# A change to a kernel

A Trainium2 kernel in Tile. Each change is traced through the code before it is run; then its result is given, and at the end why.

## The inputs

From the reference program:

~~~python
D_MODEL = 1024
BATCH = 1
SEQ = 512
DEPTH = 2
N_MIXERS = 2
N_Q_HEADS = 8
N_KV_HEADS = 2
HEAD_DIM = D_MODEL // N_Q_HEADS
Q_PER_KV = N_Q_HEADS // N_KV_HEADS
ROT_DIM = HEAD_DIM // 4
ROPE_THETA = 500000.0
WINDOW = 128
BLOCK = 128
D_RNN = 3 * D_MODEL // 2
N_RNN_BLOCKS = 16
RNN_BLOCK_W = D_RNN // N_RNN_BLOCKS
CONV_W = 4
CONV_LEFT = 2
LRU_C = 8.0
D_FF = 4 * D_MODEL
DN_ALPHA = (2.0 * DEPTH) ** 0.25
DN_BETA = (8.0 * DEPTH) ** -0.25
LN_EPS = 1e-5
ADA_INIT = 0.5
N_ATTN_LAYERS = (DEPTH + N_MIXERS - 1) // N_MIXERS
N_RNN_LAYERS = DEPTH // N_MIXERS
kernel_name = "hybrid_swa_rglru_adaln_deepnorm_encoder"
_drawn_inputs = setup_inputs
def setup_inputs(seed: int = 0) -> dict:
    key = jax.random.key(seed)
    ks = jax.random.split(key, 24)
    nrm = lambda k, shape, s: jax.random.normal(k, shape, jnp.float32) * s
    u = jax.random.uniform(ks[17], (N_RNN_LAYERS, 2, D_RNN), jnp.float32, 0.9, 0.999)
    s_lam = u ** (1.0 / LRU_C)
    lam = jnp.log(s_lam) - jnp.log1p(-s_lam)
    return {
        "x": nrm(ks[0], (BATCH, SEQ, D_MODEL), 1.0),
        "c": nrm(ks[1], (BATCH, D_MODEL), 1.0),
        "ada_w": nrm(ks[2], (DEPTH, 2, D_MODEL, 3 * D_MODEL), ADA_INIT * D_MODEL ** -0.5),
        "ada_b": nrm(ks[3], (DEPTH, 2, 3 * D_MODEL), 0.01),
        "ln_g": 1.0 + nrm(ks[4], (DEPTH, 2, D_MODEL), 0.02),
        "ln_b": nrm(ks[5], (DEPTH, 2, D_MODEL), 0.02),
        "attn_w_in": nrm(ks[6], (N_ATTN_LAYERS, D_MODEL, (N_Q_HEADS + 2 * N_KV_HEADS) * HEAD_DIM), D_MODEL ** -0.5),
        "attn_w_out": nrm(ks[7], (N_ATTN_LAYERS, N_Q_HEADS * HEAD_DIM, D_MODEL), DN_BETA * (N_Q_HEADS * HEAD_DIM) ** -0.5),
        "attn_sinks": nrm(ks[8], (N_ATTN_LAYERS, N_Q_HEADS), 1.0),
        "rnn_w_in": nrm(ks[9], (N_RNN_LAYERS, D_MODEL, 2 * D_RNN), D_MODEL ** -0.5),
        "rnn_conv_w": nrm(ks[10], (N_RNN_LAYERS, CONV_W, D_RNN), CONV_W ** -0.5),
        "rnn_conv_b": nrm(ks[11], (N_RNN_LAYERS, D_RNN), 0.01),
        "rnn_w_a": nrm(ks[12], (N_RNN_LAYERS, 2, N_RNN_BLOCKS, RNN_BLOCK_W, RNN_BLOCK_W), RNN_BLOCK_W ** -0.5),
        "rnn_b_a": nrm(ks[13], (N_RNN_LAYERS, 2, D_RNN), 0.01),
        "rnn_w_x": nrm(ks[14], (N_RNN_LAYERS, 2, N_RNN_BLOCKS, RNN_BLOCK_W, RNN_BLOCK_W), RNN_BLOCK_W ** -0.5),
        "rnn_b_x": nrm(ks[15], (N_RNN_LAYERS, 2, D_RNN), 0.01),
        "rnn_lam": lam,
        "rnn_w_out": nrm(ks[16], (N_RNN_LAYERS, D_RNN, D_MODEL), DN_BETA * D_RNN ** -0.5),
        "mlp_w1": nrm(ks[18], (DEPTH, D_MODEL, D_FF), D_MODEL ** -0.5),
        "mlp_w2": nrm(ks[19], (DEPTH, D_FF, D_MODEL), DN_BETA * D_FF ** -0.5),
    }
def setup_inputs(seed=0):
    import zlib
    import numpy as np
    out = dict(_drawn_inputs(seed))
    spreads = {}
    factors = {'attn_sinks': 8.0, 'rnn_conv_b': 3.113, 'rnn_b_a': 64.0, 'rnn_b_x': 30.086}
    for name, (base, spread) in spreads.items():
        noise = np.random.default_rng([zlib.crc32(name.encode()), seed]).standard_normal(out[name].shape)
        drawn = base * np.exp(spread * noise) if base else spread * noise
        out[name] = __import__('jax').numpy.asarray(drawn.astype(out[name].dtype))
    for name, factor in factors.items():
        out[name] = (out[name] * factor).astype(out[name].dtype)
    return out
~~~

## The kernel

This version passes the check below. Parts that the changes do not touch are left out, as marked.

~~~python
import math
from contextlib import ExitStack
import numpy as np
import concourse.bass as bass
import concourse.tile as tile
from concourse import mybir
F32 = mybir.dt.float32
F32R = mybir.dt.float32r
AF = mybir.ActivationFunctionType
ALU = mybir.AluOpType
D = 1024
S = 512
KT = 8
TB = 4
NH = 8
D_RNN = 1536
D_FF = 4096
BW = 96
ALPHA = 4.0 ** 0.25
EPS = 1e-5
QSCALE = 128 ** -0.5
THETA = 500000.0
N_WQ = 8
N_ATTN = N_WQ + 2 + 3 + 8
N_MLP = 64
U_ATTN = 0
U_MLP0 = U_ATTN + N_ATTN
U_RNN = U_MLP0 + N_MLP
N_RNN = 24 + 8 + 12
U_MLP1 = U_RNN + N_RNN
N_UNITS = U_MLP1 + N_MLP
def rnn_perm():
    perm = []
    for g in range(4):
        for j in range(3):
            b = 4 * g + j
            perm += list(range(b * BW, b * BW + BW))
            lo = (4 * g + 3) * BW + 32 * j
            perm += list(range(lo, lo + 32))
    return np.array(perm)
# ... lines 41 to 56 left out
def pack(inp):
# ... lines 58 to 72 left out
    W = np.zeros((N_UNITS, 128, 1024), x.dtype)
# ... lines 74 to 82 left out
    def mtile(w, m):
        return w.reshape(-1, 128, w.shape[1])[:, :, m * 128 : (m + 1) * 128].transpose(1, 0, 2).reshape(128, -1)
    def kpair(w, k, fh):
        return (
            w[k * 128 : (k + 2) * 128, fh * 512 : (fh + 1) * 512].reshape(2, 128, 512).transpose(1, 0, 2).reshape(128, 1024)
        )
# ... lines 89 to 105 left out
    ga, gx = f["rnn_w_a"][0], f["rnn_w_x"][0]
    for i, s in enumerate(rnn_schedule()):
        u = U_RNN + i
        if s[0] == "xr":
            W[u] = mtile(wx, 3 * s[1] + s[2])
        elif s[0] == "gate":
            W[u] = mtile(wg, 3 * s[1] + s[2])
        elif s[0] == "g":
            g, d = s[1], s[2]
            for kind, w in ((0, ga), (1, gx)):
                for j in range(4):
                    o = (kind * 4 + j) * BW
                    W[u, :BW, o : o + BW] = w[d, 4 * g + j]
        else:
            _, c, fh, kp = s
            W[u] = kpair(wo, c * 6 + 2 * kp, fh)
    out["W"] = W
    cols = [f["rnn_conv_w"][0][j][perm].reshape(12, 128).T for j in range(4)]
    cols.append(f["rnn_conv_b"][0][perm].reshape(12, 128).T)
    cols += [f["rnn_lam"][0][d][perm].reshape(12, 128).T for d in range(2)]
    out["rcols"] = np.ascontiguousarray(np.stack(cols, 1))
    gb = np.zeros((128, 4, 16), x.dtype)
    for d in range(2):
        gb[:BW, 2 * d] = f["rnn_b_a"][0][d].reshape(16, BW).T
        gb[:BW, 2 * d + 1] = f["rnn_b_x"][0][d].reshape(16, BW).T
    out["gb"] = gb
    out["sinks"] = np.ascontiguousarray(np.broadcast_to(f["attn_sinks"][0], (128, NH)))
    inv = (THETA ** (-np.arange(0, 32, 2, dtype=np.float64) / 32)).astype(np.float32)
    ang = (np.arange(S, dtype=np.float32)[:, None] * inv[None]).astype(np.float64)
    cs, sn = np.cos(ang).T, np.sin(ang).T
    out["rope"] = np.stack([np.concatenate([cs, cs]), np.concatenate([-sn, sn])], 1).astype(np.float32)
    q, kk = np.arange(128)[:, None], np.arange(384)[None]
    out["mask"] = np.where((kk >= q) & (kk <= q + 256), 0.0, -1e30).astype(np.float32)
    out["ident"] = np.eye(128, dtype=np.float32)
    return out
class Kernel:
    def __init__(self, nc, tc, I, O, ctx):
        self.nc, self.tc, self.I, self.O = nc, tc, I, O
        self.sb = ctx.enter_context(tc.tile_pool(name="sb", bufs=1))
        self.sm = ctx.enter_context(tc.tile_pool(name="sm", bufs=3))
        self.pp = ctx.enter_context(tc.tile_pool(name="pp", bufs=8, space=bass.MemoryType.PSUM))
        self.dr = ctx.enter_context(tc.tile_pool(name="dr", bufs=1, space=bass.MemoryType.DRAM))
        t = self.region
        self.NW, self.NR = 6, 4
        self.w = [t(f"w{i}", 2048) for i in range(self.NW)]
        self.raw = [t(f"raw{i}", 1024) for i in range(self.NR)]
        self.ht = t("ht", 8192)
        self.hid = [t(f"hid{i}", 512) for i in range(16)]
        self.xb = [t(f"xb{i}", 1024) for i in range(TB)]
        self.rows = [t(f"row{i}", 1024) for i in range(5)]
        self.ex = [t(f"ex{i}", 512) for i in range(17)]
        self.ident = t("ident", 128)
        self.free_w = list(range(self.NW))
        self.free_r = list(range(self.NR))
        self.unit_slot, self.unit_raw = {}, {}
        self.next_dma = self.next_conv = 0
        self.limit = N_UNITS
        self.bgq = []
        self.n_conv = 0
        self.modes = ["AV"]
        self.banned = None
    def region(self, name, n):
        return self.sb.tile([128, n], F32, tag=name, name=name)
    def renew(self, kind, idx):
        n = {"hid": 512, "xb": 1024, "ex": 512, "w": 2048}[kind]
        for i in idx:
            getattr(self, kind)[i] = self.region(f"{kind}{i}", n)
    def small(self, tag, n=4):
        return self.sm.tile([128, n], F32, tag=tag, name=tag)
    def ps(self):
        return self.pp.tile([128, 512], F32, tag="ps", name="ps")
    def unit_cols(self, u):
        if u < N_WQ and u % 2 == 1:
            return 128, 768
        if U_RNN <= u < U_MLP1 and self.rseq[u - U_RNN][0] == "g":
            return BW, 768
        return 128, 1024
    def dma_unit(self):
        u = self.next_dma
        if u >= self.limit or not self.free_r:
            return False
        r = self.free_r.pop(0)
        self.unit_raw[u] = r
        p, n = self.unit_cols(u)
        self.nc.sync.dma_start(out=self.raw[r][:p, :n], in_=self.I["W"][u, :p, :n])
        self.next_dma += 1
        return True
    def conv_unit(self):
        u = self.next_conv
        if u >= self.next_dma or not self.free_w:
            return False
        r = self.unit_raw[u]
        s = self.free_w.pop(0)
        self.unit_slot[u] = s
        p, n = self.unit_cols(u)
        src = self.raw[r][:p, :n]
        hi = self.w[s][:p, :n].bitcast(F32R)
        lo = self.w[s][:p, 1024 : 1024 + n].bitcast(F32R)
        mode = self.modes[self.n_conv % len(self.modes)]
        if mode[0] == "A":
            self.nc.scalar.copy(out=hi, in_=src)
        elif mode[0] == "V":
            self.nc.vector.tensor_copy(out=hi, in_=src)
        else:
            self.nc.gpsimd.tensor_scalar(out=hi, in0=src, scalar1=1.0, scalar2=None, op0=ALU.mult)
        eng = self.nc.vector if mode[1] == "V" else self.nc.gpsimd
        eng.tensor_tensor(out=lo, in0=src, in1=hi.bitcast(F32), op=ALU.subtract)
        self.free_r.append(r)
        self.next_conv += 1
        self.n_conv += 1
        return True
    def prep(self, last, ahead=2):
        while self.next_conv <= min(last + ahead, self.limit - 1):
            while self.next_dma <= self.next_conv:
                assert self.dma_unit()
            if not self.conv_unit():
                break
        assert self.next_conv > last or last >= self.limit
        while self.next_dma < self.limit and self.next_dma <= last + ahead + self.NR and len(self.free_r) > self.keep_raw:
            self.dma_unit()
    keep_raw = 0
    def done(self, u):
        s = self.unit_slot.pop(u)
        if s != self.banned:
            self.free_w.append(s)
    def W(self, u, a, b, p=128):
        t = self.w[self.unit_slot[u]]
        return t[:p, a:b].bitcast(F32R), t[:p, 1024 + a : 1024 + b].bitcast(F32R)
    def mm3(self, out, l, r, start, stop):
        mm = self.nc.tensor.matmul
        (lh, ll), (rh, rl) = l, r
        mm(out, lhsT=lh, rhs=rh, start=start, stop=False, skip_group_check=True)
        mm(out, lhsT=lh, rhs=rl, start=False, stop=False, skip_group_check=True)
        mm(out, lhsT=ll, rhs=rh, start=False, stop=stop, skip_group_check=True)
    def split(self, src, hi, lo, f32=None):
        self.nc.scalar.copy(out=hi, in_=src)
        self.nc.vector.tensor_tensor(out=lo, in0=src, in1=hi.bitcast(F32), op=ALU.subtract)
    def HT(self, k, lo=0, hi=512):
        a = k * 512
        return self.ht[:, a + lo : a + hi].bitcast(F32R), self.ht[:, 4096 + a + lo : 4096 + a + hi].bitcast(F32R)
    def HID(self, k, lo=0, hi=512):
        return self.hid[2 * k][:, lo:hi].bitcast(F32R), self.hid[2 * k + 1][:, lo:hi].bitcast(F32R)
    def bg(self, n=1):
        for _ in range(n):
            if self.bgq:
                self.bgq.pop(0)()
    def flush_bg(self):
        while self.bgq:
            self.bg()
    def gemv_tasks(self, idx, part, acc, dst, sink_row=None, red=None):
        nc = self.nc
        state = {}
        def load(k):
            def f():
                if k < KT:
                    assert self.free_r
                    r = self.free_r.pop(0)
                    state[k] = r
                    nc.sync.dma_start(
                        out=self.raw[r][:, :], in_=self.I["adaw"][idx, k * 128 : (k + 1) * 128, part * D : (part + 1) * D]
                    )
                if k == 0:
                    nc.gpsimd.memset(acc, 0.0)
                    nc.sync.dma_start(out=acc[0:1, :], in_=self.I["adab"][idx : idx + 1, part * D : (part + 1) * D])
                if k > 0:
                    r = state.pop(k - 1)
                    nc.vector.scalar_tensor_tensor(
                        out=acc, in0=self.raw[r][:, :], scalar=self.sc[:, k - 1 : k], in1=acc, op0=ALU.mult, op1=ALU.add
                    )
                    self.free_r.append(r)
            return f
        def reduce():
            for h in range(2):
                c = slice(h * 512, h * 512 + 512)
                t = dst[:, c] if dst is not None else red[h][:, :]
                nc.gpsimd.partition_all_reduce(t, acc[:, c], 128, bass.bass_isa.ReduceOp.add)
                if sink_row is not None:
                    nc.sync.dma_start(out=self.mods[sink_row : sink_row + 1, c], in_=t[0:1, :])
        return [load(k) for k in range(KT + 1)] + [reduce]
    def load_ln_rows(self, i):
        nc = self.nc
        nc.sync.dma_start(out=self.rows[1][:, :], in_=self.I["lng"][i].partition_broadcast(128))
        nc.sync.dma_start(out=self.rows[2][:, :], in_=self.I["lnb"][i].partition_broadcast(128))
    def mod_rows(self, tmp):
        v = self.nc.vector
        r = self.rows
        v.scalar_tensor_tensor(out=tmp, in0=r[3][:, :], scalar=1.0, in1=r[2][:, :], op0=ALU.add, op1=ALU.mult)
        v.tensor_tensor(out=r[4][:, :], in0=r[4][:, :], in1=tmp, op=ALU.add)
        v.scalar_tensor_tensor(out=r[3][:, :], in0=r[3][:, :], scalar=1.0, in1=r[1][:, :], op0=ALU.add, op1=ALU.mult)
    def evac(self, t, fh, psum, first, final):
        nc = self.nc
        c0 = fh * 512
        xs = self.xb[t][:, c0 : c0 + 512]
        tmp = self.ex[14 + (t & 1)][:, :] if final else self.ex[1 + 2 * (t & 1)][:, :]
        nc.vector.scalar_tensor_tensor(
            out=tmp, in0=self.rows[0][:, c0 : c0 + 512], scalar=1.0, in1=psum[:, :], op0=ALU.add, op1=ALU.mult
        )
        if first:
            nc.vector.scalar_tensor_tensor(out=xs, in0=xs, scalar=ALPHA, in1=tmp, op0=ALU.mult, op1=ALU.add)
        elif final:
            nc.vector.tensor_tensor(out=xs, in0=xs, in1=tmp, op=ALU.add)
        else:
            nc.gpsimd.tensor_tensor(out=xs, in0=xs, in1=tmp, op=ALU.add)
        if final:
            if fh == 0:
                self.st[t] = self.small(f"st{t}", 12)
            nc.vector.bn_stats(out=self.st[t][:, fh * 6 : fh * 6 + 6], in_=xs)
    def ln_block(self, t, last=False):
        nc = self.nc
        v = nc.vector
        xs = self.xb[t][:, :]
        mv = self.small("mv", 8)
        v.bn_aggr(out=mv[:, 0:2], in_=self.st[t][:, :].rearrange("p (a b) -> p a b", a=2))
        nc.scalar.activation(out=mv[:, 2:3], in_=mv[:, 1:2], func=AF.Sqrt, bias=self.eps[:, 0:1])
        v.tensor_scalar(out=mv[:, 3:4], in0=mv[:, 1:2], scalar1=EPS, scalar2=None, op0=ALU.add)
        v.reciprocal(out=mv[:, 4:5], in_=mv[:, 2:3])
        v.scalar_tensor_tensor(out=mv[:, 5:6], in0=mv[:, 4:5], scalar=mv[:, 3:4], in1=mv[:, 4:5], op0=ALU.mult, op1=ALU.mult)
        v.tensor_scalar(out=mv[:, 5:6], in0=mv[:, 5:6], scalar1=-0.5, scalar2=1.5, op0=ALU.mult, op1=ALU.add)
        v.tensor_tensor(out=mv[:, 6:7], in0=mv[:, 4:5], in1=mv[:, 5:6], op=ALU.mult)
        mu, rstd = mv[:, 0:1], mv[:, 6:7]
        for fh in range(2):
# ... lines 327 to 329 left out
            h = self.ex[4 * (t & 1) + 2 * fh][:, :]
            g, b = (self.rows[1], self.rows[2]) if last else (self.rows[3], self.rows[4])
            v.scalar_tensor_tensor(out=u, in0=xh, scalar=mu, in1=g[:, c], op0=ALU.subtract, op1=ALU.mult)
            v.scalar_tensor_tensor(out=h, in0=u, scalar=rstd, in1=b[:, c], op0=ALU.mult, op1=ALU.add)
            if last:
                nc.sync.dma_start(out=self.O[t * 128 : t * 128 + 128, c], in_=h)
                continue
            pt = self.ps()
# ... lines 338 to 349 left out
    def warm_sqrt(self):
        s = self.small("warm", 1)
        self.nc.scalar.activation(out=s, in_=self.eps[:, 0:1], func=AF.Sqrt)
    def m_tiles(self, units, sink, nsplit):
        i = 0
        while i < len(units):
# ... lines 356 to 359 left out
            for half in range(2 if n > 1 else 1):
                lo, hi = (half * 256, half * 256 + 256) if n > 1 else (0, 512)
                for u, p in zip(grp, tiles):
                    for k in range(KT):
                        self.mm3(p[:, lo:hi], self.W(u, k * 128, k * 128 + 128), self.HT(k, lo, hi), k == 0, k == KT - 1)
                    if half == 1 or n == 1:
                        sink(u, p)
                        self.done(u)
# ... lines 368 to 370 left out
    def out_tiles(self, u0, npair, act, sink, t_outer):
        us = [u0 + i for i in range(npair)]
        if not t_outer:
            tiles = [self.ps() for _ in range(TB)]
            for kp in range(npair):
                u = us[kp]
# ... lines 377 to 392 left out
        for t in range(TB):
            p = self.ps()
            for kp in range(npair):
                self.prep(us[kp], ahead=max(0, min(2, us[0] + self.NW - 1 - us[kp])))
                for i in range(2):
                    k = 2 * kp + i
                    self.mm3(
                        p[:, :], act(k, t * 128, t * 128 + 128), self.W(us[kp], i * 512, i * 512 + 512), k == 0, k == 2 * npair - 1
                    )
                if t == TB - 1:
                    self.done(us[kp])
            sink(t, p)
    def setup(self):
        nc, I = self.nc, self.I
        t = self.region
        self.rseq = rnn_schedule()
        self.sc = t("sc", 8)
        self.eps = t("eps", 1)
        self.ones = t("ones", 1)
        self.ab0 = t("ab0", 16)
        self.sinks = t("sinks", 8)
        self.rc = t("rc", 84)
        self.gb = t("gb", 64)
        self.s8 = t("s8", 48)
        self.st = {}
        self.mods = self.dr.tile([4, 1024], F32, tag="mods", name="mods")
        cT, sg = self.small("cT", 8), self.small("sg", 8)
        nc.sync.dma_start(out=cT, in_=I["cT"])
        nc.sync.dma_start(out=self.ab0[:, :], in_=I["ab0"].rearrange("p a b -> p (a b)"))
        nc.gpsimd.memset(self.eps, EPS)
        nc.gpsimd.memset(self.ones, 1.0)
        nc.scalar.activation(out=sg, in_=cT, func=AF.Sigmoid)
        nc.vector.tensor_tensor(out=self.sc[:, :], in0=cT, in1=sg, op=ALU.mult)
    def late_consts(self):
        nc, I = self.nc, self.I
        nc.sync.dma_start(out=self.ident[:, :], in_=I["ident"])
        nc.sync.dma_start(out=self.sinks[:, :], in_=I["sinks"])
    def rope_split(self, psum, hi, lo, tmp, sw):
        nc = self.nc
        nc.scalar.copy(out=tmp, in_=psum)
        r = tmp[0:32]
        nc.vector.stream_shuffle(out=sw[0:32], in_=r, mask=[(i + 16) % 32 for i in range(32)])
        e = nc.gpsimd
        e.tensor_tensor(out=sw[0:32], in0=sw[0:32], in1=self.sin, op=ALU.mult)
        e.tensor_tensor(out=r, in0=r, in1=self.cos, op=ALU.mult)
        e.tensor_tensor(out=r, in0=r, in1=sw[0:32], op=ALU.add)
        nc.scalar.copy(out=hi, in_=tmp)
        nc.vector.tensor_tensor(out=lo, in0=tmp, in1=hi.bitcast(F32), op=ALU.subtract)
    def attn(self):
        nc, I = self.nc, self.I
        v = nc.vector
        hid = self.hid
        def OT(h, lo=0, hi=512):
            if h < 4:
                return self.HID(h, lo, hi)
            a = (h - 4) * 1024
            return self.ht[:, a + lo : a + hi].bitcast(F32R), self.ht[:, a + 512 + lo : a + 512 + hi].bitcast(F32R)
        def KTt(kv, lo, hi):
            return self.HID(4 + kv, lo, hi)
        def V(t, lo, hi):
            return hid[12 + t][:, lo:hi].bitcast(F32R), hid[12 + t][:, 256 + lo : 256 + hi].bitcast(F32R)
        def Q(h, lo, hi):
            a = self.ex[2 * (h % 5)], self.ex[2 * (h % 5) + 1]
            return a[0][:, lo:hi].bitcast(F32R), a[1][:, lo:hi].bitcast(F32R)
        qf = [self.ex[10], self.ex[11]]
        sw = [self.rows[4][:, 0:512], self.rows[4][:, 512:1024]]
        self.cos, self.sin = self.rows[3][0:32, 0:512], self.rows[3][0:32, 512:1024]
        mask = self.ex[12][:, 0:384]
        acc0 = [self.rows[0][:, 0:512], self.rows[0][:, 512:1024]]
        cols = self.region("cols", 16)
        def ada_chunk(j):
            acc = acc0[j % 2]
            for kk in range(4):
                r = self.free_r.pop(0)
                nc.sync.dma_start(out=self.raw[r][:, :], in_=I["ada0"][4 * j + kk])
                for i in range(2):
                    k = 2 * kk + i
                    src = self.raw[r][:, i * 512 : i * 512 + 512]
                    if k == 0:
                        v.tensor_scalar(out=acc, in0=src, scalar1=self.sc[:, 0:1], scalar2=None, op0=ALU.mult)
                    else:
                        v.scalar_tensor_tensor(out=acc, in0=src, scalar=self.sc[:, k : k + 1], in1=acc, op0=ALU.mult, op1=ALU.add)
                self.free_r.append(r)
        def mod_cols(j):
            acc = acc0[j % 2]
# ... lines 478 to 495 left out
        tiles = []
# ... lines 497 to 540 left out
        def PT(j, n):
            t, hi, lo = pt_at[j]
            return self.xb[t][:, hi : hi + n].bitcast(F32R), self.xb[t][:, lo : lo + n].bitcast(F32R)
        n_s = [0]
        srings = [self.xb[3][:, 0:384], self.xb[3][:, 512:896], self.ex[13][:, 0:384], self.ex[14][:, 0:384]]
        def sring():
            n_s[0] += 1
            return srings[n_s[0] % 4]
# ... lines 549 to 574 left out
            def transposes(b, s, j0):
                for i in range(s.shape[1] // 128):
                    j = j0 + i
                    if j not in pj:
                        pj[j] = self.ps()
                    o = b * 128 - q_lo[j]
                    nc.tensor.transpose(pj[j][:, o : o + 128], s[:, i * 128 : i * 128 + 128], self.ident[:, :])
            def put(j):
                hi, lo = PT(j, pt_n[j])
                self.split(pj[j][:, : pt_n[j]], hi, lo)
# ... lines 585 to 597 left out
        for h in range(3):
# ... lines 599 to 606 left out
            self.bg(3)
        self.bgq += self.gemv_tasks(1, 1, accv, self.rows[3]) + self.gemv_tasks(1, 0, accv, self.rows[4])
        self.load_ln_rows(0)
        for h in range(3, 8):
# ... lines 611 to 613 left out
        for t in range(TB):
            nc.sync.dma_start(out=self.xb[t][:, :], in_=I["x"][:, t, :])
        self.renew("ex", range(10))
        self.flush_bg()
        self.mod_rows(accv)
        self.keep_raw = 0
        self.warm_sqrt()
        self.out_tiles(uo, 4, OT, lambda t, p: self.evac(t, 0, p, True, False) or self.stats(t, 0), False)
        self.out_tiles(uo + 4, 4, OT, self.last_sink(first=True), True)
    def stats(self, t, fh):
        xs = self.xb[t][:, fh * 512 : fh * 512 + 512]
        if fh == 0:
            self.st[t] = self.small(f"st{t}", 12)
        self.nc.vector.bn_stats(out=self.st[t][:, fh * 6 : fh * 6 + 6], in_=xs)
    def last_sink(self, first=False, last=False):
        def f(t, p):
            self.evac(t, 1, p, first, False if first else True)
            if first:
                self.stats(t, 1)
            self.ln_block(t, last)
        return f
    def mlp(self, u0, nsplit, last):
        nc = self.nc
        for c in range(4):
            b = u0 + c * 16
            def sink(u, p, b=b):
                i = u - b
                r = self.ex[12 + (i & 1)]
                hi, lo = self.HID(i)
                nc.scalar.activation(out=r[:, :], in_=p[:, :], func=AF.Relu)
                nc.scalar.activation(out=hi, in_=r[:, :], func=AF.Square)
                q = self.ex[5 + 2 * (i & 1)]
                nc.vector.tensor_tensor(out=q[:, :], in0=r[:, :], in1=r[:, :], op=ALU.mult)
                nc.vector.tensor_tensor(out=lo, in0=q[:, :], in1=hi.bitcast(F32), op=ALU.subtract)
            self.m_tiles([b + m for m in range(8)], sink, nsplit if c == 0 else 0)
            fin = c == 3
            self.out_tiles(b + 8, 4, self.HID, lambda t, p: self.evac(t, 0, p, c == 0, fin), False)
            if fin:
                self.warm_sqrt()
                self.out_tiles(b + 12, 4, self.HID, self.last_sink(last=last), True)
            else:
                self.out_tiles(b + 12, 4, self.HID, lambda t, p: self.evac(t, 1, p, c == 0, False), False)
    def load_mods(self, gate, shift, scale, ln, tmp):
        nc = self.nc
        self.load_ln_rows(ln)
        nc.sync.dma_start(out=self.rows[0][:, :], in_=self.mods[gate].partition_broadcast(128))
        if scale is not None:
            nc.sync.dma_start(out=self.rows[3][:, :], in_=self.mods[scale].partition_broadcast(128))
            nc.sync.dma_start(out=self.rows[4][:, :], in_=self.mods[shift].partition_broadcast(128))
            self.mod_rows(tmp)
    def rnn_cols(self):
        nc, I = self.nc, self.I
        v = nc.vector
        nc.sync.dma_start(out=self.rc[:, :], in_=I["rcols"].rearrange("p a b -> p (a b)"))
        nc.sync.dma_start(out=self.gb[:, :], in_=I["gb"].rearrange("p a b -> p (a b)"))
        lam = self.rc[:, 60:84]
        e, s, s2, p, m = (self.ex[10][:, 24 * i : 24 * i + 24] for i in range(5))
        nc.scalar.activation(out=e, in_=lam, func=AF.Abs)
        nc.scalar.activation(out=e, in_=e, func=AF.Exp, scale=-1.0)
        v.tensor_scalar(out=s, in0=e, scalar1=2.0, scalar2=None, op0=ALU.add)
        v.reciprocal(out=s, in_=s)
        v.tensor_tensor(out=s, in0=s, in1=e, op=ALU.mult)
        v.tensor_tensor(out=s2, in0=s, in1=s, op=ALU.mult)
        n = 8
        v.tensor_scalar(out=p, in0=s2, scalar1=1.0 / (2 * n + 1), scalar2=1.0 / (2 * n - 1), op0=ALU.mult, op1=ALU.add)
        for i in range(n - 2, -1, -1):
            v.tensor_tensor(out=p, in0=p, in1=s2, op=ALU.mult)
            v.tensor_scalar(out=p, in0=p, scalar1=1.0 / (2 * i + 1), scalar2=None, op0=ALU.add)
        v.tensor_tensor(out=p, in0=p, in1=s, op=ALU.mult)
        v.tensor_scalar(out=m, in0=lam, scalar1=-1.0, scalar2=0.0, op0=ALU.mult, op1=ALU.max)
        v.scalar_tensor_tensor(out=p, in0=p, scalar=2.0, in1=m, op0=ALU.mult, op1=ALU.add)
        v.tensor_scalar(out=self.s8[:, 0:24], in0=p, scalar1=-8.0, scalar2=None, op0=ALU.mult)
        v.tensor_scalar(out=self.s8[:, 24:48], in0=p, scalar1=8.0, scalar2=None, op0=ALU.mult)
    def rnn(self, nsplit):
        nc = self.nc
        v, gp, act = nc.vector, nc.gpsimd, nc.scalar
        ex, rows = self.ex, self.rows
        rc = self.rc
        NW = self.NW
# ... lines 693 to 695 left out
        XC = [ex[j] for j in range(3)]
        XCH = [ex[3 + j] for j in range(3)]
        XCL = [ex[6 + j] for j in range(3)]
        GEL = [ex[9 + j] for j in range(3)]
        pool = [rows[i][:, h * 512 : h * 512 + 512] for i in range(5) for h in range(2)] + [ex[12][:, :], ex[13][:, :]]
        RI = {(d, kind, j): pool[(d * 2 + kind) * 3 + j] for d in range(2) for kind in range(2) for j in range(3)}
        TH = []
        A2 = [self.acc2[:, 0:512], self.acc2[:, 512:1024]]
        DH, DL = self.hid[12][:, :], self.hid[13][:, :]
        def Y(k, lo=0, hi=512):
            if k < 6:
                return self.HID(k, lo, hi)
            return self.HT(k - 6, lo, hi)
        def gel(g, j):
            return GEL[j][:, :] if g < 3 else xr[j]
        def xr_tiles(g, ns):
            u0 = at["xr", g]
            self.m_tiles([u0 + i for i in range(3)], lambda u, p: act.copy(out=xr[u - u0], in_=p[:, :]), ns)
        def gate_tiles(g):
            u0 = at["gate", g]
            def sink(u, p):
                act.activation(out=gel(g, u - u0), in_=p[:, :], func=AF.Gelu_apprx_tanh)
            self.m_tiles([u0 + i for i in range(3)], sink, 0)
# ... lines 719 to 751 left out
        items = [(d, j) for j in range(3) for d in range(2)]
# ... lines 753 to 781 left out
        at = {}
# ... lines 783 to 807 left out
        self.load_mods(0, 1, 2, 2, self.acc2)
        self.banned = None
        self.renew("w", [NW - 1])
        self.free_w.append(NW - 1)
        self.renew("ex", range(3, 9))
        for c in range(2):
            for fh in range(2):
                u0 = at["out", c, fh]
                f = lambda k, lo, hi: Y(c * 6 + k, lo, hi)
                if c == 1 and fh == 1:
                    self.warm_sqrt()
                    self.out_tiles(u0, 3, f, self.last_sink(), True)
                else:
                    self.out_tiles(u0, 3, f, lambda t, p: self.evac(t, fh, p, c == 0, c == 1), False)
    def build(self, stop=99):
        self.acc2 = self.region("acc2", 1024)[:, :]
        self.setup()
        self.attn()
        if stop == 1:
            return self.dump()
        acc, red = self.acc2, self.ex[8:10]
        self.bgq += self.gemv_tasks(1, 2, acc, self.rows[0])
        self.bgq += self.gemv_tasks(2, 1, acc, self.rows[3]) + self.gemv_tasks(2, 0, acc, self.rows[4])
        self.bgq.append(lambda: self.load_ln_rows(1))
        self.bgq.append(lambda: self.mod_rows(acc))
        for row, (idx, part) in enumerate(((2, 2), (3, 0), (3, 1), (3, 2))):
            self.bgq += self.gemv_tasks(idx, part, acc, None, row, red)
        self.bgq.append(self.rnn_cols)
        self.keep_raw, self.bg_rate = 2, 2
        self.mlp(U_MLP0, 2, False)
        assert not self.bgq
        self.keep_raw = 0
        if stop == 2:
            return self.dump()
        self.rnn(2)
        if stop == 3:
            return self.dump()
        self.renew("hid", range(14, 16))
        self.load_mods(3, None, None, 3, self.acc2)
        self.mlp(U_MLP1, 2, True)
    def dump(self):
        for t in range(4):
            self.nc.sync.dma_start(out=self.O[t * 128 : t * 128 + 128, :], in_=self.xb[t][:, :])
def kernel(**inputs):
    import concourse.bacc as bacc
    from concourse.bass_utils import run_bass_kernel_spmd
    arrays = pack(inputs)
    nc = bacc.Bacc("TRN2", target_bir_lowering=False, num_devices=1)
    I = {
        k: nc.dram_tensor(f"in_{k}", a.shape, mybir.dt.from_np(a.dtype), kind="ExternalInput").ap() for k, a in arrays.items()
    }
    O = nc.dram_tensor("out_y", (S, D), F32, kind="ExternalOutput").ap()
    with tile.TileContext(nc) as tc, ExitStack() as ctx:
        Kernel(nc, tc, I, O, ctx).build()
    r = run_bass_kernel_spmd(nc, [{f"in_{k}": a for k, a in arrays.items()}], core_ids=[0])
    return r.results[0]["out_y"].reshape(1, S, D)
~~~

## The check

Each version is built for the chip and then run in the instruction-level simulator with its race detector on. The run must end, and the outputs must be finite and agree with the reference within bounds. A version can fail by a data race, a semaphore race, a deadlock, NaN or inf, wrong values, a read of memory that it has not written, or a refusal by the build. The simulator fills memory that was never written with NaN and refuses most reads of bytes that still belong to an earlier tile. Tile gives a tile its slot at its first write; tiles of one tag take their slots in the order in which the code first writes them, while other ready work may be reordered; a deadlock over slots is found when the kernel is built.

## Change 1, to the kernel above

~~~diff
--- before.py
+++ after.py
@@ -138,13 +138,288 @@
     out["mask"] = np.where((kk >= q) & (kk <= q + 256), 0.0, -1e30).astype(np.float32)
     out["ident"] = np.eye(128, dtype=np.float32)
     return out
+class Tile_:
+    def __init__(self, kind, tag, n):
+        self.kind, self.tag, self.n = kind, tag, n
+        self.real = None
+    def __getitem__(self, key):
+        return View(self, 0, 128, np.arange(self.n), ())[key]
+class View:
+    def __init__(self, tile_, p0, p1, cols, ops):
+        self.tile, self.p0, self.p1, self.cols, self.ops = tile_, p0, p1, cols, ops
+    @property
+    def shape(self):
+        return (self.p1 - self.p0,) + self.cols.shape
+    def __getitem__(self, key):
+        if not isinstance(key, tuple):
+            key = (key,)
+        a, b, _ = key[0].indices(self.p1 - self.p0)
+        cols = self.cols[key[1:]] if len(key) > 1 else self.cols
+        return View(self.tile, self.p0 + a, self.p0 + b, cols, self.ops + (("i", key),))
+    def rearrange(self, pat, **kw):
+        cols = self.cols.reshape(next(iter(kw.values())), -1)
+        return View(self.tile, self.p0, self.p1, cols, self.ops + (("r", pat, kw),))
+    def bitcast(self, dt):
+        return View(self.tile, self.p0, self.p1, self.cols, self.ops + (("b", dt),))
+    def partition_broadcast(self, n):
+        return View(self.tile, self.p0, self.p1, self.cols, self.ops + (("pb", n),))
+    def mask(self):
+        g = -(-self.tile.n // 32)
+        m = 0
+        for c in np.unique(self.cols // g):
+            m |= 1 << int(c)
+        out = 0
+        for q in range(self.p0 // 32, (self.p1 + 31) // 32):
+            out |= m << (40 * q)
+        return out
+    def get(self):
+        v = self.tile.real[:, :]
+        for op in self.ops:
+            if op[0] == "i":
+                v = v[op[1]]
+            elif op[0] == "r":
+                v = v.rearrange(op[1], **op[2])
+            elif op[0] == "pb":
+                v = self.tile.real[0].partition_broadcast(op[1])
+            else:
+                v = v.bitcast(op[1])
+        return v
+class Op:
+    __slots__ = ("eng", "fn", "args", "kw", "cost", "prio", "deps", "users", "ndep", "table", "psum", "end", "start", "idx", "nbytes", "ins")
+TABLES = {"Exp": 1, "Tanh": 1, "Sigmoid": 2, "Sqrt": 3, "Gelu_apprx_tanh": 4}
+class Program:
+    N_PSUM = 8
+    LATENCY = {"tensor": 200, "scalar": 140, "vector": 135, "gpsimd": 120, "sync": 950}
+    def latency(self, a, b):
+        if a == b and a != "sync":
+            return 0
+        return self.LATENCY[a] + {"tensor": 80, "gpsimd": 30}.get(b, 0)
+    def __init__(self):
+        self.ops, self.hist, self.owner, self.offset = [], {}, {}, 0
+        self.psum_left = {}
+        for e in ("tensor", "scalar", "vector", "gpsimd", "sync"):
+            setattr(self, e, Engine(self, e))
+    def add(self, eng, fn, args, kw):
+        writes, reads = [], []
+        first = fn in ("matmul", "transpose", "memset", "partition_all_reduce")
+        for i, a in enumerate(args):
+            if isinstance(a, Tile_):
+                raise TypeError
+            if isinstance(a, View):
+                (writes if first and i == 0 else reads).append(a)
+        for k, a in kw.items():
+            if isinstance(a, View):
+                (writes if k in ("out", "accum_out") else reads).append(a)
+        op = Op()
+        op.idx = len(self.ops)
+        op.eng, op.fn, op.args, op.kw = eng, fn, args, kw
+        op.prio = op.idx + self.offset
+        op.deps, op.users = set(), []
+        op.psum = {v.tile for v in reads + writes if v.tile.kind == "ps"}
+        for t in op.psum:
+            self.psum_left[t] = self.psum_left.get(t, 0) + 1
+        for vs, wr in ((reads, False), (writes, True)):
+            for v in vs:
+                key = v.tile if v.tile.kind == "ps" else (v.tile.kind, v.tile.tag)
+                m = v.mask()
+                if self.owner.get(key) is not v.tile:
+                    v.tile.before = {o for o, _, _ in self.hist.pop(key, ())}
+                    self.owner[key] = v.tile
+                op.deps |= v.tile.before
+                h = self.hist.setdefault(key, [])
+                keep = []
+                for o, om, ow in h:
+                    if (om & m) and (wr or ow) and o is not op:
+                        op.deps.add(o)
+                    if wr and o is not op:
+                        om &= ~m
+                    if om:
+                        keep.append((o, om, ow))
+                keep.append((op, m, wr))
+                self.hist[key] = keep
+        self.price(op, reads, writes)
+        self.ops.append(op)
+    def price(self, op, reads, writes):
+        n = 1
+        w = writes[0] if writes else reads[0]
+        for d in w.shape[1:]:
+            n *= d
+        op.table, op.nbytes = 0, 0
+        ps = any(v.tile.kind == "ps" for v in reads)
+        aps = sum(isinstance(op.kw.get(k), View) for k in ("scalar1", "scalar2", "scalar", "bias", "scale", "accum_out"))
+        if op.eng == "tensor":
+            op.cost = 109 if op.fn == "transpose" else max(107, n * 0.4167 + 3)
+        elif op.eng == "scalar":
+            op.cost = n * 0.833 + (51 if ps else 94) + 93 * aps
+            op.table = TABLES.get(op.kw["func"].name, 0) if "func" in op.kw else 0
+        elif op.eng == "vector":
+            if op.fn == "bn_stats":
+                op.cost = 602
+            elif op.fn in ("tensor_scalar", "tensor_copy") and not ps:
+                op.cost = n * 0.52 + 69 + 60 * aps
+            else:
+                op.cost = n * 1.042 + 65 + (60 if aps else 0)
+        elif op.eng == "gpsimd":
+            op.cost = {"memset": n * 0.85, "tensor_scalar": n * 1.05 + 105, "partition_all_reduce": n * 7.0}.get(op.fn, n * 2.105 + 147)
+        else:
+            p = w.shape[0]
+            op.nbytes = p * n * 4
+            op.cost = 480
+        op.end = op.start = None
+    def schedule(self):
+        import heapq
+        for op in self.ops:
+            op.ndep = len(op.deps)
+            for d in op.deps:
+                d.users.append(op)
+        first_use = {}
+        for op in self.ops:
+            for t in op.psum:
+                first_use.setdefault(t, len(first_use))
+        waiting_ps = sorted(first_use.values())
+        import bisect
+        allocated, left, free = set(), dict(self.psum_left), self.N_PSUM
+        bank_at = [0.0] * self.N_PSUM
+        engines = ("tensor", "scalar", "vector", "gpsimd", "sync")
+        now = {e: 0.0 for e in engines}
+        table = 0
+        dma_free = 0.0
+        pend = {e: [] for e in engines}
+        avail = {e: [] for e in engines}
+        order = []
+        def push(op):
+            t = 0.0
+            for d in op.deps:
+                t = max(t, d.end + self.latency(d.eng, op.eng))
+            heapq.heappush(pend[op.eng], (t, op.prio, op.idx, op))
+        for op in self.ops:
+            if op.ndep == 0:
+                push(op)
+        total = len(self.ops)
+        while len(order) < total:
+            best = None
+            for e in engines:
+                p, a = pend[e], avail[e]
+                if not p and not a:
+                    continue
+                if not a or (p and p[0][0] <= now[e]):
+                    if not a:
+                        now_e = max(now[e], p[0][0])
+                    else:
+                        now_e = now[e]
+                    while p and p[0][0] <= now_e:
+                        t, pr, ix, op = heapq.heappop(p)
+                        heapq.heappush(a, (pr, ix, op, t))
+                skipped, pick = [], None
+                while a:
+                    it = heapq.heappop(a)
+                    op = it[2]
+                    new = [t for t in op.psum if t not in allocated]
+                    if new:
+                        oldest = waiting_ps[0] if waiting_ps else None
+                        need = len(new)
+                        if free < need or (free - need < 1 and first_use[new[0]] != oldest):
+                            skipped.append(it)
+                            if len(skipped) > 60:
+                                break
+                            continue
+                    pick = it
+                    break
+                if pick is not None and e == "scalar" and pick[2].table not in (0, table):
+                    alt = []
+                    while a and len(alt) < 40:
+                        it = heapq.heappop(a)
+                        alt.append(it)
+                        if it[2].table in (0, table) and it[0] < pick[0] + 400 and not any(t not in allocated for t in it[2].psum):
+                            alt[-1], pick = pick, it
+                            break
+                    for it in alt:
+                        heapq.heappush(a, it)
+                for it in skipped:
+                    heapq.heappush(a, it)
+                if pick is None:
+                    if pend[e] :
+                        t = max(now[e], pend[e][0][0])
+                        cand = (t, None, e)
+                        if best is None or cand[0] < best[0]:
+                            best = (t, "idle", e, None)
+                    continue
+                st = max(now[e], pick[3])
+                heapq.heappush(a, pick)
+                if best is None or st < best[0] or (st == best[0] and best[1] == "idle"):
+                    best = (st, "run", e, pick)
+            if best is None:
+                raise RuntimeError("no instruction can run: PSUM")
+            st, what, e, it = best
+            if what == "idle":
+                if now[e] >= st:
+                    t, pr, ix, op = heapq.heappop(pend[e])
+                    heapq.heappush(avail[e], (pr, ix, op, t))
+                else:
+                    now[e] = st
+                continue
+            a = avail[e]
+            a.remove(it)
+            heapq.heapify(a)
+            op = it[2]
+            for t in op.psum:
+                if t not in allocated:
+                    allocated.add(t)
+                    free -= 1
+                    waiting_ps.remove(first_use[t])
+                    st = max(st, bank_at.pop(0))
+            cost = op.cost
+            if e == "scalar" and op.table not in (0, table):
+                table = op.table
+                cost += 1283
+            op.start = st
+            if e == "sync":
+                now[e] = st + op.cost
+                b = max(st + 1200, dma_free)
+                dma_free = b + op.nbytes / 360.0
+                op.end = dma_free
+            else:
+                op.end = st + cost
+                now[e] = op.end
+            order.append(op)
+            for t in op.psum:
+                left[t] -= 1
+                if left[t] == 0:
+                    free += 1
+                    bank_at.append(op.end + self.latency(e, "tensor"))
+                    bank_at.sort()
+            for u in op.users:
+                u.ndep -= 1
+                if u.ndep == 0:
+                    push(u)
+        order.sort(key=lambda o: (o.start, o.idx))
+        return order
+    def emit(self, nc, tc, pools):
+        fix = lambda a: self.real(a, pools)
+        with tc.manual_schedule():
+            for op in self.schedule():
+                args = [fix(a) for a in op.args]
+                kw = {k: fix(a) for k, a in op.kw.items()}
+                op.ins = getattr(getattr(nc, op.eng), op.fn)(*args, **kw)
+    def real(self, a, pools):
+        if not isinstance(a, View):
+            return a
+        t = a.tile
+        if t.real is None:
+            pool = pools[t.kind]
+            shape = [1, t.n] if t.kind == "dr" else [128, t.n]
+            tag = "ps" if t.kind == "ps" else t.tag
+            t.real = pool.tile(shape, F32, tag=tag, name=tag)
+        return a.get()
+class Engine:
+    def __init__(self, prog, name):
+        self.prog, self.name = prog, name
+    def __getattr__(self, fn):
+        return lambda *a, **k: self.prog.add(self.name, fn, a, k)
 class Kernel:
-    def __init__(self, nc, tc, I, O, ctx):
-        self.nc, self.tc, self.I, self.O = nc, tc, I, O
-        self.sb = ctx.enter_context(tc.tile_pool(name="sb", bufs=1))
-        self.sm = ctx.enter_context(tc.tile_pool(name="sm", bufs=3))
-        self.pp = ctx.enter_context(tc.tile_pool(name="pp", bufs=8, space=bass.MemoryType.PSUM))
-        self.dr = ctx.enter_context(tc.tile_pool(name="dr", bufs=1, space=bass.MemoryType.DRAM))
+    def __init__(self, I, O):
+        self.nc, self.I, self.O = Program(), I, O
+        self.n_small = {}
         t = self.region
         self.NW, self.NR = 6, 4
         self.w = [t(f"w{i}", 2048) for i in range(self.NW)]
@@ -165,15 +440,16 @@
         self.modes = ["AV"]
         self.banned = None
     def region(self, name, n):
-        return self.sb.tile([128, n], F32, tag=name, name=name)
+        return Tile_("sb", name, n)
     def renew(self, kind, idx):
         n = {"hid": 512, "xb": 1024, "ex": 512, "w": 2048}[kind]
         for i in idx:
             getattr(self, kind)[i] = self.region(f"{kind}{i}", n)
     def small(self, tag, n=4):
-        return self.sm.tile([128, n], F32, tag=tag, name=tag)
+        i = self.n_small[tag] = self.n_small.get(tag, -1) + 1
+        return self.region(f"{tag}_{i % 3}", n)[:, :]
     def ps(self):
-        return self.pp.tile([128, 512], F32, tag="ps", name="ps")
+        return Tile_("ps", "ps", 512)
     def unit_cols(self, u):
         if u < N_WQ and u % 2 == 1:
             return 128, 768
@@ -280,7 +556,7 @@
                 t = dst[:, c] if dst is not None else red[h][:, :]
                 nc.gpsimd.partition_all_reduce(t, acc[:, c], 128, bass.bass_isa.ReduceOp.add)
                 if sink_row is not None:
-                    nc.sync.dma_start(out=self.mods[sink_row : sink_row + 1, c], in_=t[0:1, :])
+                    nc.sync.dma_start(out=self.mods[sink_row][0:1, c], in_=t[0:1, :])
         return [load(k) for k in range(KT + 1)] + [reduce]
     def load_ln_rows(self, i):
         nc = self.nc
@@ -415,12 +691,12 @@
         self.gb = t("gb", 64)
         self.s8 = t("s8", 48)
         self.st = {}
-        self.mods = self.dr.tile([4, 1024], F32, tag="mods", name="mods")
+        self.mods = [Tile_("dr", f"mods{i}", 1024) for i in range(4)]
         cT, sg = self.small("cT", 8), self.small("sg", 8)
         nc.sync.dma_start(out=cT, in_=I["cT"])
         nc.sync.dma_start(out=self.ab0[:, :], in_=I["ab0"].rearrange("p a b -> p (a b)"))
-        nc.gpsimd.memset(self.eps, EPS)
-        nc.gpsimd.memset(self.ones, 1.0)
+        nc.gpsimd.memset(self.eps[:, :], EPS)
+        nc.gpsimd.memset(self.ones[:, :], 1.0)
         nc.scalar.activation(out=sg, in_=cT, func=AF.Sigmoid)
         nc.vector.tensor_tensor(out=self.sc[:, :], in0=cT, in1=sg, op=ALU.mult)
     def late_consts(self):
@@ -656,10 +932,10 @@
     def load_mods(self, gate, shift, scale, ln, tmp):
         nc = self.nc
         self.load_ln_rows(ln)
-        nc.sync.dma_start(out=self.rows[0][:, :], in_=self.mods[gate].partition_broadcast(128))
+        nc.sync.dma_start(out=self.rows[0][:, :], in_=self.mods[gate][0:1, :].partition_broadcast(128))
         if scale is not None:
-            nc.sync.dma_start(out=self.rows[3][:, :], in_=self.mods[scale].partition_broadcast(128))
-            nc.sync.dma_start(out=self.rows[4][:, :], in_=self.mods[shift].partition_broadcast(128))
+            nc.sync.dma_start(out=self.rows[3][:, :], in_=self.mods[scale][0:1, :].partition_broadcast(128))
+            nc.sync.dma_start(out=self.rows[4][:, :], in_=self.mods[shift][0:1, :].partition_broadcast(128))
             self.mod_rows(tmp)
     def rnn_cols(self):
         nc, I = self.nc, self.I
@@ -848,6 +1124,17 @@
     def dump(self):
         for t in range(4):
             self.nc.sync.dma_start(out=self.O[t * 128 : t * 128 + 128, :], in_=self.xb[t][:, :])
+def launch(nc, I, O, stop=99):
+    k = Kernel(I, O)
+    k.build(stop)
+    with tile.TileContext(nc) as tc, ExitStack() as ctx:
+        pools = {
+            "sb": ctx.enter_context(tc.tile_pool(name="sb", bufs=1)),
+            "ps": ctx.enter_context(tc.tile_pool(name="pp", bufs=8, space=bass.MemoryType.PSUM)),
+            "dr": ctx.enter_context(tc.tile_pool(name="dr", bufs=1, space=bass.MemoryType.DRAM)),
+        }
+        k.nc.emit(nc, tc, pools)
+    return k.nc
 def kernel(**inputs):
     import concourse.bacc as bacc
     from concourse.bass_utils import run_bass_kernel_spmd
@@ -857,7 +1144,6 @@
         k: nc.dram_tensor(f"in_{k}", a.shape, mybir.dt.from_np(a.dtype), kind="ExternalInput").ap() for k, a in arrays.items()
     }
     O = nc.dram_tensor("out_y", (S, D), F32, kind="ExternalOutput").ap()
-    with tile.TileContext(nc) as tc, ExitStack() as ctx:
-        Kernel(nc, tc, I, O, ctx).build()
+    launch(nc, I, O)
     r = run_bass_kernel_spmd(nc, [{f"in_{k}": a for k, a in arrays.items()}], core_ids=[0])
     return r.results[0]["out_y"].reshape(1, S, D)
~~~

### Trace

1. The hunks, in order.
 - New classes `Tile_`, `View`, `Op`, `Program`, `Engine`: a recorder, a dependency tracker over (kind, tag), a list scheduler with 8 PSUM banks, and an emitter.
 - `Kernel.__init__`: pools go, `self.nc` becomes `Program()`, `n_small` is new.
 - `region`, `small`, `ps`: symbolic tiles. Small tags become `f"{tag}_{i % 3}"` in pool `sb` with bufs=1.
 - `reduce`, `setup`, `load_mods`: `mods` becomes four DRAM tiles `[1, 1024]`. `memset` takes slices of `eps` and `ones`.
 - `launch`: builds, opens pools `sb`, `ps` (bufs=8) and `dr`, then emits. `kernel` calls it.

2. Does a recorded view replay to the same bytes? `get` starts from `self.tile.real[:, :]` and applies the stored ops. `self.st[t][:, :].rearrange("p (a b) -> p a b", a=2)` reshapes 12 columns to (2, 6), and the real rearrange gets the same pattern. `tmp[0:32]` stores a one-element key, keeps all columns and replays as a partition slice. `bitcast(F32R)` keeps 4 bytes, so column numbers hold. Replay agrees in the printed uses.

3. The DRAM rows: `self.mods[sink_row][0:1, c]` writes columns 0:512 and then 512:1024 of one tile. The read is `self.mods[gate][0:1, :].partition_broadcast(128)`, replayed as `self.tile.real[0].partition_broadcast(op[1])`. That drops earlier slices, but the only earlier slice is the whole row. Rows 0 to 3 are written by the four tasks of `enumerate(((2, 2), (3, 0), (3, 1), (3, 2)))`. `load_mods(0, 1, 2, ...)` and `load_mods(3, ...)` read exactly those, after `assert not self.bgq`.

4. Are writers recognised? `writes` takes `out`, `accum_out`, and the first positional argument of `matmul`, `transpose`, `memset`, `partition_all_reduce`. Printed calls: `mm(out, lhsT=..., rhs=...)`, `transpose(pj[j][...], s, ident)`, `memset(acc, 0.0)`, `partition_all_reduce(t, acc[:, c], ...)`; everything else uses `out=`. Scalars such as `scalar=mv[:, 3:4]` and `bias=self.eps[:, 0:1]` are keyword views and count as reads. Printed operands are views, not bare tiles; the repaired `memset(self.eps[:, :], EPS)` was the bare case.

5. Masks: for n=2048, g=64 and the top bit is 31; for n=84, g=3 and the top is 27; for n=1, g=1. Each quadrant has 40 bits, so none overlap. Partitions 0:96 give quadrants 0, 1, 2; row 0:1 gives quadrant 0. Granularity is only ever coarser than the access.

6. Does pruning lose an order? On a write, older entries lose `m`, and any entry with an overlap was first put in `op.deps`. A pruned reader is therefore behind the new write, which stays in the history. For an in-place op the read entry is kept because `o is not op` is false. A renewed tile takes `before` from the whole popped history, so every access to it comes after the old tile's last users. An op reading the old tile and writing the new one under one tag would depend on itself; `renew("ex", range(3, 9))` is followed by fresh writes, and no such op is printed.

7. Small rings: "mv" calls 0, 1, 2, 3 get mv_0, mv_1, mv_2, mv_0. Three copies of each tag existed before through bufs=3, so the bytes do not grow. `st0` at its fourth use returns to st0_0 after earlier readers, by `before`.

8. Is the emitted list topological? `push` sets t to at least `d.end`, costs are positive, and `order.sort(key=lambda o: (o.start, o.idx))` puts a dependency first. Each engine's `now` only grows, so its order survives the sort. Semaphore waits for data are then Tile's, taken from this one linear order, so these waits alone cannot form a cycle in the in-order queues.

9. PSUM slots: 8 zeros in `bank_at`, `free` = 8. The ninth tile can start only after `bank_at.pop(0)`, which is the end of a dead tile's last-picked op plus a latency. Its first write therefore sorts behind the dead tile's uses, and at most 8 tiles are alive at any point of the list. The last free bank goes only to the oldest unallocated tile. Could all 8 be held by tiles that wait on an unallocated one? In `transposes`, `pj[j]` spans several blocks, whose scores need further banks; the score loop is left out, so this is not closed by a printed line. Failure would raise `no instruction can run: PSUM`.

10. A sharper question: PSUM dependencies are per 16-column group, not per bank. The Trainium skill says a matmul with the start flag clears the written bits of its whole 2 KiB bank in the quadrants it writes, so a group that starts in a bank and quadrant where another group is open destroys the other's partial sum. `m_tiles` puts columns 0:256 and 256:512 of one tile in two groups, each with `k == 0` as start, and no mask overlap orders them. Can half 1 start while half 0 is open?

11. Following that: one half is 8 × 3 = 24 matmuls chained by their shared columns. Same-engine latency is 0, so the next link is ready when the previous ends, and its index is lower than half 1's. Half 1 overtakes only if half 0 stalls on an input that half 1 does not need yet. The activations: half 0 needs tokens 0:256 and half 1 needs 256:512, produced by `ln_block` in order t = 0, 1, 2, 3, with the out-projection of t = 2, 3 between. The half-1 operands come later, so this path does not invert in practice. The weights: matmuls 1 and 2 need the `hi` half, matmul 3 needs `lo`. A late `lo` with ready activations would let half 1 in. At mlp start `ahead = min(2, us[0] + self.NW - 1 - us[kp])` has two units converted during the preceding `t_outer` stage, whose tail is long, and `nsplit` is 2. The stall thus looks unreached there. It is closed by the timing in the scheduler's model, not by a dependency; which units are split is in left-out lines.

12. Other shared banks: fp32 transposes into `pj[j]` are each complete alone, so cleared bits cost nothing. `out_tiles` has one group per bank. The accumulation in scores, gates and mod_cols is left out.

13. Names and space: `self.tc`, `self.sb`, `self.sm`, `self.pp`, `self.dr` have no printed reader left. `evac(...) or self.stats(t, 0)` still works, since evac returns None. `tc.manual_schedule()` and `.name` on the activation enum are builder features whose working here is assumed. SBUF totals do not grow.

14. Weighing: recording, replay, masks and order hold on the printed lines. The riskiest access is half 1's starting matmul in the bank of an unfinished half 0; what holds it back is `op.prio = op.idx + self.offset` with zero same-engine latency and inputs prepared in time. If it failed, wrong values would appear; second comes a PSUM deadlock in the scheduler. The forecast is a pass, with moderate confidence.

Verdict before the run: it passes the check (chance of passing: 67 in 100).

### Result

The version passed the check.

## Why change 1 passed

A near version deadlocked:

~~~text
DeadlockException: Deadlock detected!
Tile w5_5832 (needed by I-5833, InstTensorCopy from kernel.py::393) is waiting for a slot of tag 'w5' (without tag= or offset=, a tile's tag is its name) of pool 'sb' (bufs=1); all of that tag's slots are held by w5_4498.
If the tiles on a line above must be live at the same time, raise bufs= for their tag or give some of them another tag.
  line 1137, in kernel: launch(nc, I, O)
  line 1120, in launch: with tile.TileContext(nc) as tc, ExitStack() as ctx:
~~~

From that version to this one (the hunks that bear on the fault; 5 others are left out):

~~~diff
--- before.py
+++ after.py
@@ -219,4 +223,8 @@
                 key = v.tile if v.tile.kind == "ps" else (v.tile.kind, v.tile.tag)
                 m = v.mask()
+                if self.owner.get(key) is not v.tile:
+                    v.tile.before = {o for o, _, _ in self.hist.pop(key, ())}
+                    self.owner[key] = v.tile
+                op.deps |= v.tile.before
                 h = self.hist.setdefault(key, [])
                 keep = []
@@ -237,15 +245,17 @@
         for d in w.shape[1:]:
             n *= d
-        op.table, op.lat, op.nbytes = 0, self.SEM, 0
+        op.table, op.nbytes = 0, 0
         ps = any(v.tile.kind == "ps" for v in reads)
         aps = sum(isinstance(op.kw.get(k), View) for k in ("scalar1", "scalar2", "scalar", "bias", "scale", "accum_out"))
         if op.eng == "tensor":
-            op.cost = 109 if op.fn == "transpose" else max(60, n * 0.4167 + 3)
+            op.cost = 109 if op.fn == "transpose" else max(107, n * 0.4167 + 3)
         elif op.eng == "scalar":
             op.cost = n * 0.833 + (51 if ps else 94) + 93 * aps
             op.table = TABLES.get(op.kw["func"].name, 0) if "func" in op.kw else 0
         elif op.eng == "vector":
-            if op.fn in ("tensor_scalar", "tensor_copy") and not ps:
-                op.cost = n * 0.52 + 60 + 60 * aps
+            if op.fn == "bn_stats":
+                op.cost = 602
+            elif op.fn in ("tensor_scalar", "tensor_copy") and not ps:
+                op.cost = n * 0.52 + 69 + 60 * aps
             else:
                 op.cost = n * 1.042 + 65 + (60 if aps else 0)
~~~

The riskiest place is a region renewed under one tag of the `sb` pool, which has `bufs=1`. `renew("w", [NW - 1])` makes a new `w5` tile, and a scheduler that reorders freely should emit every use of the old one before the first write of the new one, since a later use can deadlock over the slot.

Here `add` enforces that. When the owner of `("sb", "w5")` changes, `v.tile.before = {o for o, _, _ in self.hist.pop(key, ())}` collects the accesses still in the history, and `op.deps |= v.tile.before` puts every op of the new tile behind them. Pruned entries are already ordered before a later entry.

The near version lacks these lines and orders only by overlapping column masks. A conversion writes `hi` in columns 0 to 1023 and `lo` from 1024 on. The write of `hi` of the new tile need not wait for old accesses of the other columns, so it could be emitted while the old tile still had uses to come. The message fits: `w5_5832`, needed by I-5833, an InstTensorCopy, waits for the slot that `w5_4498` holds. The message does not name the late use of `w5_4498`; likely it is an access of the columns from 1024 on. The cost and latency numbers also differ, but they only shift timing and guarantee no order between tiles. Tile found the deadlock while building.

On a chip. No chip run of this version is shown, and a pass in the simulator leaves that open.

The trace in hindsight. The forecast was right. Step 6 decided it: it named `before`, the popped history and the ordering of a renewed tile's every access after the old tile's users; it did not describe the slot deadlock that follows without it. Step 6 cites `renew("ex", range(3, 9))`, while the near version broke on `w5`.

One sentence of step 6 is the wrong way round: "A pruned reader is therefore behind the new write". The reader is in the new write's `op.deps`, so it comes before that write; the step's conclusion stands, since whatever waits for the write also waits for the reader.



The result settles step 9's doubt about all 8 banks being held and step 13's about `tc.manual_schedule()`. Step 11 rested on a guess about timing and on left-out lines of `m_tiles`; the pass shows only that this schedule gave right values.

To carry over. When a kernel's own scheduler reorders instructions over tiles that share a one-slot tag, check that every access of the new tile depends on all remaining accesses of the old one, not only on those whose columns overlap.
